# A change to a kernel

A Trainium2 kernel in raw Bass. Each change is traced through the code before it is run; then its result is given, and at the end why.

## The inputs

From the reference program:

~~~python
D_MODEL = 1024
BATCH = 1
SEQ = 512
DEPTH = 1
NSA_HEADS = 8
NSA_KV_HEADS = 2
NSA_GROUP = NSA_HEADS // NSA_KV_HEADS
HEAD_DIM = 64
CMP_BLOCK = 32
CMP_STRIDE = 16
CMP_HIDDEN = 256
SEL_BLOCK = 64
SEL_TOPK = 8
WINDOW = 256
WIN_QBLOCK = 128
FORCE_SCORE = 1.0e4
RET_HEADS = 4
RET_QK_DIM = 64
RET_V_DIM = 128
RET_CHUNK = 128
D_FF = 4 * D_MODEL
ROPE_THETA = 10000.0
EPS = 1e-6
NEG_INF = -1.0e30
NSA_Q_DIM = NSA_HEADS * HEAD_DIM
NSA_KV_DIM = NSA_KV_HEADS * HEAD_DIM
NSA_GATE_DIM = 3 * NSA_HEADS
RET_QK_WIDTH = RET_HEADS * RET_QK_DIM
RET_V_WIDTH = RET_HEADS * RET_V_DIM
MIX_WIDTH = NSA_Q_DIM + RET_V_WIDTH
IN_SIZES = [NSA_Q_DIM, NSA_KV_DIM, NSA_KV_DIM, NSA_KV_DIM, NSA_KV_DIM, NSA_KV_DIM, NSA_KV_DIM,
            NSA_GATE_DIM, RET_QK_WIDTH, RET_QK_WIDTH, RET_V_WIDTH, RET_V_WIDTH]
IN_WIDTH = sum(IN_SIZES)
MLSTM_HEADS = 4
MLSTM_WIDTH = D_MODEL
MLSTM_VDIM = MLSTM_WIDTH // MLSTM_HEADS
MLSTM_QKDIM = MLSTM_VDIM // 2
MLSTM_CONV = 4
MLSTM_CHUNK = 64
def setup_inputs(seed=0):
    out = dict(first_inputs(seed))
    for name, value in second_inputs(seed + 1).items():
        if name != "x":
            out[name + "_2"] = value
    return out
def setup_inputs(seed=0):
    import zlib
    import numpy as np
    out = dict(_drawn_inputs(seed))
    spreads = {}
    factors = {'q_norm_w': 8.0,
     'k_norm_w': 8.0,
     'cmp_pe_k': 30.894,
     'cmp_pe_v': 7.093,
     'ret_norm_w': 3.652}
    for name, (base, spread) in spreads.items():
        noise = np.random.default_rng([zlib.crc32(name.encode()), seed]).standard_normal(out[name].shape)
        drawn = base * np.exp(spread * noise) if base else spread * noise
        out[name] = __import__('jax').numpy.asarray(drawn.astype(out[name].dtype))
    for name, factor in factors.items():
        out[name] = (out[name] * factor).astype(out[name].dtype)
    return out
~~~

## The kernel

This version passes the check below. Parts that the changes do not touch are left out, as marked.

~~~python
import math
from contextlib import ExitStack
import numpy as np
import concourse.bass as bass
from concourse import mybir
F32 = mybir.dt.float32
F32R = mybir.dt.float32r
ALU = mybir.AluOpType
ACT = mybir.ActivationFunctionType
AX = mybir.AxisListType.X
P = 128
S = 512
NT = S // P
D = 1024
DC = D // P
# ... lines 16 to 33 left out
VALUES = {"va": (3, 280, [[0, 1, 2, 3, 4], [5, 6, 7]]), "rv": (4, 512, [[0, 1, 2, 3], [4, 5, 6, 7]])}
# ... lines 35 to 45 left out
    for at, name in ((12, "rv"), (2, "va")):
# ... lines 47 to 87 left out
CON = {}
# ... lines 89 to 104 left out
    put("eps", np.tile([[RMS_EPS, LN_EPS]], (P, 1)))
# ... lines 106 to 120 left out
def build(nc, d, out):
    ctx = ExitStack()
    with ctx:
        sems = {}
        def sem(name):
            if name not in sems:
                sems[name] = ctx.enter_context(nc.semaphore(name))
            return sems[name]
# ... lines 129 to 134 left out
        def at(name, shape, off, dt=F32):
            return nc.alloc_sbuf_tensor_at(name, shape, dt, offset=off)
# ... lines 137 to 149 left out
        offX = region(16384)
        X = at("X", [P, NT, D], offX)
# ... lines 152 to 157 stand in the diff
        st4 = new("st4", [P, NT, 2, 6])
        nmr = new("nmr", [P, NT])
        mv = new("mv", [P, NT, 2])
        sd = new("sd", [P, NT])
        sdx = new("sdx", [P, NT])
        var = new("var", [P, NT])
        tot = new("tot", [P, NT])
        dev = new("dev", [P, NT])
        dd = new("dd", [P, 8])
        AEC = new("AEC", [P, 2, NT, 4])
# ... lines 168 to 176 left out
        ident = c_("ident")
        eps = {"rms": con[:, CON["eps"][0]:CON["eps"][0] + 1], "ln": con[:, CON["eps"][0] + 1:CON["eps"][0] + 2]}
# ... lines 179 to 210 left out
        SUM, MX, NM = (at(n, [P, 64], offS + 256 * i) for i, n in enumerate(("SUM", "MX", "NM")))
# ... lines 212 to 279 left out
        GB = rest("GB", [P, 2, D])
# ... lines 281 to 312 left out
        def full(name):
            pool, b, k = product[name]
            return sem(f"full_{pool}{b}"), k
# ... lines 316 to 324 left out
            def did(self, name):
                self.given[name] = self.given.get(name, 0) + 1
                return self.given[name]
            def due(self, name, k=1):
                self.waited[name] = self.waited.get(name, 0) + k
                return self.waited[name]
        @block.tensor
        def _(pe):
# ... lines 333 to 359 left out
            def gemm_pair(names):
                two = [bank("G") for _ in names]
                for k in range(DC):
                    pe.wait_ge(sem("A_ready"), T.due("A_ready"))
                    for name, (ps, where) in zip(names, two):
                        ins = blocks_of(ps, name, Ahi, Alo, [k])
                        if k == DC - 1:
                            done(ins, name, where)
            def turn(name, srcs, pool="T", width=P, rows=P, cols=P):
                ps, where = bank(pool)
                for i, s in enumerate(srcs):
                    ins = pe.transpose(ps[0:cols, i * width:i * width + rows], s, ident[0:rows, 0:rows])
                done(ins, name, where)
            def normed_rows(s):
                eight = {}
                for i in range(NT):
                    pe.wait_ge(sem("norm_rows"), T.due("norm_rows"))
                    for k in range(DC) if i else (0, 1, 4, 5, 6, 7, 2, 3):
# ... lines 378 to 384 stand in the diff
                g = INDEX[f"{name}.0.0"]
                part = [0]
                def products(ps, q, ks, half, i, k, stop):
                    b = FIRST_BLOCK[g + 2 * half + q] + 4 * (k - ks[0])
# ... lines 389 to 394 left out
                def split_ready(q, ks, half, k):
                    pe.wait_ge(sem("lo_split"), FIRST_BLOCK[g + 2 * half + q] // 4 + k - ks[0] + 1)
# ... lines 397 to 442 left out
            pe.wait_ge(sem("ident_in"), T.due("ident_in", 16))
# ... lines 444 to 450 left out
            def value_runs(name):
                per, cols, split = VALUES[name]
# ... lines 453 to 703 left out
            def run_outputs(half):
# ... lines 705 to 707 left out
                def cols(k):
# ... lines 709 to 824 left out
        def _(act):
            A = Count()
            split = [0]
            def hi_upto(t):
                while split[0] <= min(t, NTILES - 1):
# ... lines 830 to 837 left out
                    act.activation(whi[n % 2][:], raw[n % RAW][:], ACT.Copy).then_inc(sem("hi_split"), 1)
# ... lines 839 to 844 left out
                act.wait_ge(*full(name))
                return bank_of(name)
# ... lines 847 to 862 stand in the diff
                    act.wait_ge(*full(n))
                    ps = bank_of(n)
                    if s < 2:
                        act.activation(Ahi[:, k], ps[:], ACT.Copy, scale=p_(["ln1", "ln2"][s], k))\
                           .then_inc(sem("xT_high"), 1)
                    else:
                        m = (s - 2) * 24 + k
                        act.activation(FN[s][k][:], ps[:], ACT.Identity, scale=mod[:, m + 8:m + 9],
                                       bias=mod[:, m:m + 1]).then_inc(taken(n)[0], 1)
# ... lines 872 to 878 stand in the diff
                    act.wait_ge(sem("mod_ready"), A.due("mod_ready"))
                scaled(s)
            def through(name):
                for half in range(2):
# ... lines 883 to 896 stand in the diff
            def root_of_squares(n):
                if n in NORMED:
# ... lines 899 to 902 left out
                    act.activation(RS[:], ps[:], ACT.Abs_reciprocal_sqrt, bias=eps["rms"]).then_inc(taken(f"ssq_{n}")[0], 1)
            def halves_turned(n):
# ... lines 905 to 910 left out
                for b in range(4):
                    to, fr = 32 * b, 32 * (b ^ 1)
                    ins = act.activation(Fb[r % 2][to:to + 32], F4[r % 4][fr:fr + 32], ACT.Copy)
                ins.then_inc(sem("rot_ready"), 1)
            def branch_values(i):
                act.wait_ge(*full(f"vat{i}"))
                ps = bank_of(f"vat{i}")
                act.activation(VT[:, :, i], ps[:, 0:2 * P].rearrange("p (b c) -> p b c", b=2), ACT.Copy)
                act.activation(GT[:, i], ps[:, 2 * P:2 * P + 24], ACT.Copy).then_inc(taken(f"vat{i}")[0], 1)
            def head_values(i):
                act.wait_ge(*full(f"rvt{i}"))
                act.activation(RV[:, i], bank_of(f"rvt{i}")[:].rearrange("p (h c) -> p h c", h=RET_H), ACT.Copy)\
                   .then_inc(taken(f"rvt{i}")[0], 1)
            def head_spread(h):
                act.wait_ge(sem("rvar_ready"), A.due("rvar_ready"))
                act.activation(sd[:], sd[:], ACT.Sqrt).then_inc(sem("sd_ready"), 1)
            def c_exp(i):
# ... lines 928 to 930 left out
                act.activation(cP[i % 2][:], cS[i % 2][:], ACT.Exp, scale=DH ** -0.5).then_inc(sem("ce_ready"), 1)
# ... lines 932 to 936 left out
            def exps(u):
# ... lines 938 to 941 left out
                act.activation(Pr[u % RING][:, 0:n], sS[u % RING][:, 0:n], ACT.Exp, scale=-1.0,
                                      bias=NM[:, u:u + 1], accum_out=SUM[:, u:u + 1]).then_inc(sem("e_done"), 1)
                act.wait_ge(sem("e_done"), A.did("e_done"))
            for c, n in enumerate(WIN):
# ... lines 946 to 977 left out
                if n in NORMED:
# ... lines 979 to 981 left out
                    act.activation(f[:], ps[:], ACT.Copy).then_inc(taken(n)[0], 1)
                elif n in ROPED:
                    act.activation(f[:], ps[:], ACT.Copy).then_inc(taken(n)[0], 1)
                elif n == "vc":
                    act.activation(VC[:], ps[:], ACT.Copy).then_inc(taken(n)[0], 1)
# ... lines 987 to 1040 left out
            act.activation(sd[:], sd[:], ACT.Sqrt).then_inc(sem("sd_ready"), 1)
# ... lines 1042 to 1123 left out
            def head_decay(h):
                act.wait_ge(sem("nb_ready"), A.due("nb_ready"))
                nb = bank_of(f"nb{h}")
                for j in range(NT):
                    n = S - j * P
                    if n > P:
                        ins = act.activation(E[h % 2][:, TRI[j] + P:TRI[j] + n], nb[:, (j + 1) * P:S], ACT.Exp,
                                             bias=AEC[:, 0, j, h:h + 1])
                    if j == NT - 2:
                        ins.then_inc(taken(f"nb{h}")[0], 1)
                    act.activation(E[h % 2][:, TRI[j]:TRI[j] + P], NBd[:, j, :], ACT.Exp,
                                          bias=AEC[:, 0, j, h:h + 1]).then_inc(sem("e_ready"), 1)
# ... lines 1136 to 1144 left out
                act.activation(sd[:], sd[:], ACT.Sqrt).then_inc(sem("sd_ready"), 1)
                act.wait_ge(sem("sd_ready"), A.did("sd_ready"))
            def head_rows(h):
# ... lines 1148 to 1150 left out
                for i in range(NT):
                    n = f"mn{h}.{i}"
                    act.activation(H[:, i, :], bank_of(n)[:, 0:ML_DV], ACT.Identity, scale=sd[:, i:i + 1],
                                   bias=nmr[:, i:i + 1]).then_inc(taken(n)[0], 1)
# ... lines 1155 to 1173 left out
            for k, name in enumerate(SPILLED + [""]):
# ... lines 1175 to 1179 left out
                if name:
# ... lines 1181 to 1184 left out
                    act.activation(stage[k % 3][:], ps[:], ACT.Sigmoid if kind == "om" else ACT.Identity,
                                   bias=p_(f"b_{kind}", n)).then_inc(taken(name)[0], 1)
# ... lines 1187 to 1189 left out
                if k == 1:
                    act.wait_ge(sem("if_d"), A.due("if_d"))
                    act.activation(gr[0][32:36], gr[0][32:36], ACT.Exp, scale=-1.0).then_inc(sem("act_step"), 1)
                    act.wait_ge(sem("act_step"), A.did("act_step"))
                    act.activation(gr[0][32:36], gr[0][32:36], ACT.Ln, bias=1.0).then_inc(sem("if_a"), 1)
                    act.wait_ge(sem("if_a"), A.did("if_a"))
                if k == 4:
                    act.wait_ge(sem("if_d"), A.due("if_d"))
                    act.activation(gr[0][0:4], IF[32:36], ACT.Copy).then_inc(sem("if_a"), 1)
# ... lines 1199 to 1205 left out
                if k == 10:
                    act.wait_ge(*full("aec"))
                    ps = bank_of("aec")
                    act.activation(AEC[:].rearrange("p a b c -> p (a b c)"), ps[:, 0:32], ACT.Copy).then_inc(taken("aec")[0], 1)
# ... lines 1210 to 1238 left out
            for n in range(DC):
                for x, nm, fn, bias in [(1, "gv", ACT.Copy, None), (2, "gg", ACT.Sigmoid, None),
                                        (0, "md", ACT.Copy, None)]:
# ... lines 1242 to 1247 left out
                    kw = {"bias": p_(bias, n)} if bias else {}
# ... lines 1249 to 1254 left out
            def spread_of(i):
                act.wait_ge(sem("mean_ready"), A.due("mean_ready"))
# ... lines 1257 to 1264 stand in the diff
                root(i + 1, 2)
                normed_row(i, 3)
# ... lines 1267 to 1269 left out
            normed_row(NT - 1, 3)
            scaled(3)
            for g, kg in enumerate(FF2_GROUPS):
                for j in range(kg):
# ... lines 1274 to 1276 left out
                    act.activation(FV[:], ps[:], ACT.Copy).then_inc(taken(f"fv{g}.{j}")[0], 1)
                    ps = take(f"fg{g}.{j}")
                    act.activation(GP[:, 2:2 + S], ps[:], ACT.Copy).then_inc(taken(f"fg{g}.{j}")[0], 1)
# ... lines 1280 to 1286 left out
        def _(pool):
            def low_parts(a, b):
                with pool.Fori(0, (b - a) // 2) as pair:
                    for slot in range(2):
                        pool.wait_ge(sem("hi_split"), pair * 2 + (a + slot + 1))
                        for q in range(4):
                            part = slice(512 * q, 512 * q + 512)
                            pool.tensor_tensor(wlo[slot][:, part], raw[slot][:, part], rd(whi[slot][:, part]),
                                               ALU.subtract).then_inc(sem("lo_split"), 1)
            def low_part(t):
                pool.wait_ge(sem("hi_split"), t + 1)
                for q in range(4):
                    part = slice(512 * q, 512 * q + 512)
                    pool.tensor_tensor(wlo[t % 2][:, part], raw[t % RAW][:, part], rd(whi[t % 2][:, part]),
# ... lines 1301 to 1320 left out
            pool.wait_ge(sem("A_ready"), 3 * DC)
# ... lines 1322 to 1324 left out
                low_part(t + 1)
            t = last_tile(INDEX["mix.1.1"]) + 1
# ... lines 1327 to 1333 stand in the diff
                low_part(t + 1)
            low_parts(a, NTILES - NTILES % 2)
# ... lines 1336 to 1338 left out
        def _(dve):
            v = Count()
            tt, ts, stt = dve.tensor_tensor, dve.tensor_scalar, dve.scalar_tensor_tensor
            def half_stats(i, x):
                dve.bn_stats(st4[:, i, x, :], X[:, i, x * S:(x + 1) * S]).then_inc(sem("dve_step"), 1)
                dve.wait_ge(sem("dve_step"), v.did("dve_step"))
            def row_stats(i, rms):
                ins = dve.bn_aggr(mv[:, i, :], st4[:, i].rearrange("p a b -> p (a b)"))
                if rms:
                    ins.then_inc(sem("dve_step"), 1)
                    dve.wait_ge(sem("dve_step"), v.did("dve_step"))
# ... lines 1350 to 1364 stand in the diff
                    if s < 2:
                        dve.wait_ge(sem("xT_high"), v.due("xT_high"))
                        stt(Alo[:, k], bank_of(n)[:], p_(["ln1", "ln2"][s], k), rd(Ahi[:, k]), ALU.mult, ALU.subtract)\
                            .then_inc(taken(n)[0], 1)
                        dve.wait_ge(*taken(n))
                        dve.sem_inc(sem("A_ready"), 1)
# ... lines 1371 to 1374 left out
            def add_token(name, half, i, gain=None, alpha=None):
                n = f"{name}.{half}t{i}"
                dve.wait_ge(*full(n))
                ps = bank_of(n)
                x = X[:, i, half * S:(half + 1) * S]
                if gain is None:
                    if alpha is None:
                        ins = tt(x, x, ps[:], ALU.add)
                    else:
                        ins = stt(x, x, alpha, ps[:], ALU.mult, ALU.add)
                    ins.then_inc(taken(n)[0], 1)
                    dve.wait_ge(*taken(n))
                else:
                    t = G8[2]
                    tt(t[:], ps[:], gain[:, half * S:(half + 1) * S], ALU.mult).then_inc(taken(n)[0], 1)
# ... lines 1390 to 1392 left out
                    else:
                        ins = stt(x, x, alpha, t[:], ALU.mult, ALU.add)
                    ins.then_inc(sem("dve_step"), 1)
                    dve.wait_ge(sem("dve_step"), v.did("dve_step"))
# ... lines 1397 to 1406 left out
                dve.tensor_copy(hi, f).then_inc(sem("dve_step"), 1)
                dve.wait_ge(sem("dve_step"), v.did("dve_step"))
                tt(lo, f, rd(hi), ALU.subtract).then_inc(sem(name), 1)
                dve.wait_ge(sem(name), v.did(name))
            dve.memset(dd[:, 3:4], RMS_EPS)
            dve.memset(dev[:, 0:1], 1.0).then_inc(sem("seed_ready"), 1)
            for i in range(NT):
                dve.wait_ge(sem(f"x_in{i}"), 16)
# ... lines 1415 to 1423 stand in the diff
                dve.wait_ge(*taken(f"ssq_{n}"))
                w = p_("qn") if n[0] == "q" else p_("kn", ["kc", "ks", "kw"].index(n))
                f = F4[ROPED.index(n) % 4]
                stt(f[:], f[:], w, RS[:], ALU.mult, ALU.mult).then_inc(sem("rope_in"), 1)
                dve.wait_ge(sem("rope_in"), v.did("rope_in"))
                dve.sem_inc(sem("rs_used"), 1)
# ... lines 1430 to 1437 left out
                tt(o, f[:], rope[:, 0], ALU.mult).then_inc(sem("dve_step"), 1)
                dve.wait_ge(sem("rot_ready"), r + 1)
                tt(turned_[:], turned_[:], rope[:, 1], ALU.mult).then_inc(sem("dve_step"), 1)
                v.did("dve_step")
                dve.wait_ge(sem("dve_step"), v.did("dve_step"))
                tt(o, o, turned_[:], ALU.add).then_inc(sem("roped"), 1)
                dve.wait_ge(sem("roped"), v.did("roped"))
            def blocks_of(w):
                src, pe_ = ((kc2, "pek"), (vc2, "pev"))[w]
                view = src[:].rearrange("p g (n l) -> p l g n", l=16)
                for half in range(2):
# ... lines 1449 to 1473 left out
                dve.tensor_reduce(m8[0][:], c[:], AX, ALU.max).then_inc(sem("dve_step"), 1)
                dve.wait_ge(sem("dve_step"), v.did("dve_step"))
                tt(c[:], c[:], m8[0][:].unsqueeze(2).to_broadcast([P, HEADS, NCMP_PAD]), ALU.subtract).then_inc(sem("cs_ready"), 1)
                dve.wait_ge(sem("cs_ready"), v.did("cs_ready"))
            def cmp_probs(i):
# ... lines 1479 to 1481 left out
                dve.tensor_reduce(m8[1][:], c[:], AX, ALU.add).then_inc(sem("dve_step"), 1)
                dve.wait_ge(sem("dve_step"), v.did("dve_step"))
                dve.reciprocal(m8[2][:], m8[1][:]).then_inc(sem("dve_step"), 1)
                dve.wait_ge(sem("dve_step"), v.did("dve_step"))
                tt(m8[3][:], m8[2][:], GT[:, i, 0:8], ALU.mult)
                tt(c[:], c[:], m1, ALU.mult).then_inc(sem("dve_step"), 1)
                dve.wait_ge(sem("dve_step"), v.did("dve_step"))
                tt(c[:], c[:], m8[3][:].unsqueeze(2).to_broadcast([P, HEADS, NCMP_PAD]), ALU.mult).then_inc(sem("cp_ready"), 1)
                dve.wait_ge(sem("cp_ready"), v.did("cp_ready"))
            def decayed(k):
                for j in range(NT):
                    for h in (2 * k, 2 * k + 1):
# ... lines 1494 to 1500 left out
                        dve.sem_inc(sem("rw_ready"), 1)
# ... lines 1502 to 1514 left out
                dve.bn_stats(st4[:, NT - 1, 0, :], ps[:, (NT - 1) * P:]).then_inc(sem("dve_step"), 1)
                dve.wait_ge(sem("dve_step"), v.did("dve_step"))
                for i in range(NT - 1):
                    dve.bn_aggr(mv[:, i, :], st4[:, i, 0, :])
                dve.bn_aggr(mv[:, NT - 1, :], st4[:, NT - 1, 0, :]).then_inc(sem("dve_step"), 1)
                dve.wait_ge(sem("dve_step"), v.did("dve_step"))
                ts(sd[:], mv[:, :, 1], RMS_EPS, None, ALU.add).then_inc(sem("rvar_ready"), 1)
                dve.wait_ge(sem("rvar_ready"), v.did("rvar_ready"))
                dve.wait_ge(sem("sd_ready"), v.due("sd_ready"))
                dve.reciprocal(sd[:], sd[:]).then_inc(sem("dve_step"), 1)
                dve.wait_ge(sem("dve_step"), v.did("dve_step"))
# ... lines 1526 to 1549 left out
            for c in range(3, 13):
# ... lines 1551 to 1553 left out
                else:
                    dve.wait_ge(*taken(n))
                    dve.sem_inc(sem("rope_in"), 1)
# ... lines 1557 to 1591 left out
            def inverse(u):
                dve.wait_ge(sem("e_done"), u + 2)
                dve.reciprocal(MX[:, u:u + 2], SUM[:, u:u + 2]).then_inc(sem("inverse_ready"), 1)
# ... lines 1595 to 1602 left out
            def mixed(i):
# ... lines 1604 to 1606 left out
                cols = slice(i * P, (i + 1) * P)
                dve.tensor_copy(Bhi[:, 0:4, cols], o4).then_inc(sem("dve_step"), 1)
                dve.wait_ge(sem("dve_step"), v.did("dve_step"))
                tt(Blo[:, 0:4, cols], o4, rd(Bhi[:, 0:4, cols]), ALU.subtract).then_inc(taken(f"o{i}")[0], 1)
# ... lines 1611 to 1620 left out
            for c in range(4):
                dve.sem_inc(sem("B_ready"), 1)
# ... lines 1623 to 1631 left out
            dve.sem_inc(sem("mix_done"), 1)
            def rows_of(name, s):
                for i in range(NT):
                    add_token(name, 0, i)
                    half_stats(i, 0)
                for i in range(NT):
# ... lines 1638 to 1644 stand in the diff
            ada = [0]
            def ada_tile():
                t = ada[0]
# ... lines 1648 to 1659 left out
            def s5_angles():
                dve.wait_ge(sem("s5_a"), v.due("s5_a"))
                tt(c16(1), lre, c16(0), ALU.mult).then_inc(sem("dve_step"), 1)
                dve.wait_ge(sem("dve_step"), v.did("dve_step"))
                tt(c16(2), lim, c16(0), ALU.mult).then_inc(sem("s5_d"), 1)
                dve.wait_ge(sem("s5_d"), v.did("s5_d"))
                ts(c16(8), c16(2), 1.0 / (2 * math.pi), ROUND, ALU.mult, ALU.add).then_inc(sem("dve_step"), 1)
                dve.wait_ge(sem("dve_step"), v.did("dve_step"))
                ts(c16(8), c16(8), ROUND, None, ALU.subtract).then_inc(sem("dve_step"), 1)
                dve.wait_ge(sem("dve_step"), v.did("dve_step"))
# ... lines 1670 to 1672 left out
                for k in (c1, c2, c3):
                    stt(c16(2), c16(8), -k, c16(2), ALU.mult, ALU.add).then_inc(sem("dve_step"), 1)
                    dve.wait_ge(sem("dve_step"), v.did("dve_step"))
                ts(c16(5), c16(2), math.pi - 1e-6, -math.pi + 1e-6, ALU.min, ALU.max).then_inc(sem("dve_step"), 1)
                dve.wait_ge(sem("dve_step"), v.did("dve_step"))
                stt(c16(6), c16(5), -1.0, c16(5), ALU.mult, ALU.max).then_inc(sem("dve_step"), 1)
                dve.wait_ge(sem("dve_step"), v.did("dve_step"))
                ts(c16(6), c16(6), -1.0, math.pi / 2, ALU.mult, ALU.add).then_inc(sem("s5_d"), 1)
                dve.wait_ge(sem("s5_d"), v.did("s5_d"))
            def s5_factors():
                dve.wait_ge(sem("s5_a"), v.due("s5_a", 3))
                tt(ar1, mag, co, ALU.mult).then_inc(sem("dve_step"), 1)
                dve.wait_ge(sem("dve_step"), v.did("dve_step"))
                ts(ar1, ar1, 1.0, None, ALU.subtract).then_inc(sem("dve_step"), 1)
                dve.wait_ge(sem("dve_step"), v.did("dve_step"))
                tt(ai, mag, si, ALU.mult).then_inc(sem("dve_step"), 1)
                dve.wait_ge(sem("dve_step"), v.did("dve_step"))
                tt(den, lre, lre, ALU.mult).then_inc(sem("dve_step"), 1)
                dve.wait_ge(sem("dve_step"), v.did("dve_step"))
                tt(t1, lim, lim, ALU.mult).then_inc(sem("dve_step"), 1)
                dve.wait_ge(sem("dve_step"), v.did("dve_step"))
                tt(den, den, t1, ALU.add).then_inc(sem("dve_step"), 1)
                dve.wait_ge(sem("dve_step"), v.did("dve_step"))
                dve.reciprocal(den, den).then_inc(sem("dve_step"), 1)
                dve.wait_ge(sem("dve_step"), v.did("dve_step"))
                for z, (a, b_, op) in ((zr, (ar1, ai, ALU.add)), (zi, (ai, ar1, ALU.subtract))):
                    tt(t1, a, lre, ALU.mult).then_inc(sem("dve_step"), 1)
                    dve.wait_ge(sem("dve_step"), v.did("dve_step"))
                    tt(t2, b_, lim, ALU.mult).then_inc(sem("dve_step"), 1)
                    dve.wait_ge(sem("dve_step"), v.did("dve_step"))
                    tt(z, t1, t2, op).then_inc(sem("dve_step"), 1)
                    dve.wait_ge(sem("dve_step"), v.did("dve_step"))
                    tt(z, z, den, ALU.mult).then_inc(sem("dve_step"), 1)
                    dve.wait_ge(sem("dve_step"), v.did("dve_step"))
                dve.tensor_copy(pw[:, 0, 0], co).then_inc(sem("dve_step"), 1)
                dve.wait_ge(sem("dve_step"), v.did("dve_step"))
                dve.tensor_copy(pw[:, 0, 1], si).then_inc(sem("dve_step"), 1)
                dve.wait_ge(sem("dve_step"), v.did("dve_step"))
            def s5_squares(m0, m1):
                for m in range(m0, m1):
                    tt(t1, pw[:, m, 0], pw[:, m, 0], ALU.mult).then_inc(sem("dve_step"), 1)
                    dve.wait_ge(sem("dve_step"), v.did("dve_step"))
                    tt(t2, pw[:, m, 1], pw[:, m, 1], ALU.mult).then_inc(sem("dve_step"), 1)
                    dve.wait_ge(sem("dve_step"), v.did("dve_step"))
                    tt(pw[:, m + 1, 0], t1, t2, ALU.subtract).then_inc(sem("dve_step"), 1)
                    dve.wait_ge(sem("dve_step"), v.did("dve_step"))
                    tt(t1, pw[:, m, 0], pw[:, m, 1], ALU.mult).then_inc(sem("dve_step"), 1)
                    dve.wait_ge(sem("dve_step"), v.did("dve_step"))
                    ts(pw[:, m + 1, 1], t1, 2.0, None, ALU.mult).then_inc(sem("dve_step"), 1)
                    dve.wait_ge(sem("dve_step"), v.did("dve_step"))
            def step():
                return sem("dve_step"), v.did("dve_step")
# ... lines 1725 to 1734 left out
                    tt(w_, a_i, q_r, ALU.mult).then_inc(sem("dve_step"), 1)
                    dve.wait_ge(*step())
                    tt(o_r, o_r, u, ALU.subtract)
                    tt(o_i, o_i, w_, ALU.add).then_inc(sem("dve_step"), 1)
# ... lines 1739 to 1742 left out
                tt(apw[:, 1, 1, :], mag, si, ALU.mult).then_inc(sem("dve_step"), 1)
# ... lines 1744 to 1749 left out
                    tt(dst, src, src, ALU.mult).then_inc(sem("dve_step"), 1)
                    dve.wait_ge(*step())
                dve.tensor_copy(dec[:], t1.unsqueeze(2).to_broadcast([P, S5_PAIRS, RUN])).then_inc(sem("dve_step"), 1)
# ... lines 1753 to 1755 left out
                dve.memset(stab[:, :, 0:1], 0.0).then_inc(sem("dve_step"), 1)
# ... lines 1757 to 1762 left out
                tt(b1, bri[0][:], zib, ALU.mult).then_inc(sem("dve_step"), 1)
# ... lines 1764 to 1994 left out
            def weighted(h):
                for j in range(NT):
# ... lines 1997 to 2003 left out
                    dve.sem_inc(sem("mw_ready"), 1)
            def values_out(h):
                for i in range(NT):
# ... lines 2007 to 2009 left out
                    ts(dd[:, i:i + 1], den_, -1.0, AEC[:, 1, i, h:h + 1], ALU.mult, ALU.max).then_inc(sem("dve_step"), 1)
# ... lines 2011 to 2015 left out
                dve.reciprocal(dd[:, 4:8], dd[:, 4:8]).then_inc(sem("dve_step"), 1)
# ... lines 2017 to 2019 left out
                dve.bn_aggr(mv[:, NT - 1, :], st4[:, NT - 1, 0, :]).then_inc(sem("dve_step"), 1)
                dve.wait_ge(sem("dve_step"), v.did("dve_step"))
                tt(sd[:], mv[:, :, 1], dd[:, 4:8], ALU.mult).then_inc(sem("dve_step"), 1)
                dve.wait_ge(sem("dve_step"), v.did("dve_step"))
                tt(sd[:], sd[:], dd[:, 4:8], ALU.mult).then_inc(sem("dve_step"), 1)
                dve.wait_ge(sem("dve_step"), v.did("dve_step"))
                ts(sd[:], sd[:], LN_EPS, None, ALU.add).then_inc(sem("rvar_ready"), 1)
                dve.wait_ge(sem("rvar_ready"), v.did("rvar_ready"))
                dve.wait_ge(sem("sd_ready"), v.due("sd_ready"))
                dve.reciprocal(sd[:], sd[:]).then_inc(sem("dve_step"), 1)
                dve.wait_ge(sem("dve_step"), v.did("dve_step"))
                tt(sd[:], sd[:], dd[:, 4:8], ALU.mult).then_inc(sem("dve_step"), 1)
                dve.wait_ge(sem("dve_step"), v.did("dve_step"))
                stt(nmr[:], mv[:, :, 0], -1.0, sd[:], ALU.mult, ALU.mult).then_inc(sem("hf_ready"), 1)
                dve.wait_ge(sem("hf_ready"), v.did("hf_ready"))
            def head_out(h):
                dve.wait_ge(sem(f"so_in{h % 2}"), v.due(f"so_in{h % 2}", 32))
                for c in range(2):
# ... lines 2038 to 2040 left out
                    stt(Fb[c][:], ps[:], p_("mg", k), SO[h % 2][:, c], ALU.mult, ALU.mult).then_inc(taken(f"hT{h}.{c}")[0], 1)
                    dve.wait_ge(*taken(f"hT{h}.{c}"))
                    dve.sem_inc(sem("hf_out"), 1)
                dve.sem_inc(sem("so_used"), 1)
# ... lines 2045 to 2068 left out
            dve.sem_inc(sem("heads_done"), 1)
            for n in range(DC):
# ... lines 2071 to 2080 left out
                dve.sem_inc(sem("g8_free"), 1)
# ... lines 2082 to 2084 left out
                if n >= 5:
                    gate_tile(n - 5, [0] if n < 7 else [1], G1b)
            def centred(i):
# ... lines 2088 to 2112 stand in the diff
            for i in range(NT):
                add_token("mix", 0, i, None, ALPHA)
                half_stats(i, 0)
            dve.wait_ge(sem("gb_in"), v.due("gb_in", 32))
            for i in range(NT):
# ... lines 2118 to 2130 stand in the diff
            for g, kg in enumerate(FF2_GROUPS):
                for j in range(kg):
                    k = g * 8 + j
                    dve.wait_ge(*taken(f"fg{g}.{j}"))
                    ts(FG[:], GP[:, 0:S], p_("fcw", 3 * k), p_("fcb", k), ALU.mult, ALU.add).then_inc(sem("dve_step"), 1)
                    dve.wait_ge(sem("dve_step"), v.did("dve_step"))
                    stt(FG[:], GP[:, 1:1 + S], p_("fcw", 3 * k + 1), FG[:], ALU.mult, ALU.add).then_inc(sem("dve_step"), 1)
                    dve.wait_ge(sem("dve_step"), v.did("dve_step"))
                    stt(FG[:], GP[:, 2:2 + S], p_("fcw", 3 * k + 2), FG[:], ALU.mult, ALU.add).then_inc(sem("fc_ready"), 1)
# ... lines 2140 to 2144 left out
                    dve.sem_inc(sem("fb_done"), 1)
# ... lines 2146 to 2155 left out
                for i in range(NT):
                    add_token(f"fd{g}", 1, i, G2b if g < 2 else None, ALPHA if g == 0 else None)
                    if g == 2:
# ... lines 2159 to 2165 stand in the diff
            L = Count()
            def tiles(a, b):
                pairs = (b - a) // 2
# ... lines 2169 to 2183 left out
            for i in range(NT):
                sp.dma_start(X[:, i, :], xv[i]).then_inc(sem(f"x_in{i}"), 16)
                if i == 0:
                    sp.dma_start(ident, d["con"][:, 0:P]).then_inc(sem("ident_in"), 16)
            tiles(0, 1)
            sp.dma_start(par[:], d["par"]).then_inc(sem("par_in"), 16)
            tiles(1, 2)
# ... lines 2191 to 2197 stand in the diff
            sp.wait_ge(*taken("vc"))
            sp.wait_ge(sem("roped"), 1)
            for t, src in ((kc2, K[:, 0]), (vc2, VC[:])):
# ... lines 2201 to 2212 left out
            for i in range(NT):
                sp.dma_start(X[:, i, :], xv[i]).then_inc(sem("x_again"), 16)
            n_out = last_tile(INDEX["wout.1.1"]) + 2
            tiles(n_win, n_out)
            sp.wait_ge(sem("mix_done"), L.due("mix_done"))
            sp.dma_start(cB[:], d["c"].partition_broadcast(P)).then_inc(sem("cB_in"), 16)
            for k in range(DC):
                sp.wait_ge(*full(f"xT1.{k}"))
            sp.dma_start(wif[:], d["wif"].rearrange("p (k n) -> p k n", k=DC)).then_inc(sem("wif_in"), 16)
# ... lines 2222 to 2249 left out
            sp.wait_ge(sem("u_out"), L.due("u_out", 64))
# ... lines 2251 to 2253 left out
            sp.wait_ge(sem("krows_ready"), L.due("krows_ready"))
# ... lines 2255 to 2265 left out
            sp.wait_ge(sem("y_out"), L.due("y_out", 16 * STEPS))
# ... lines 2267 to 2287 left out
            sp.wait_ge(sem("heads_done"), L.due("heads_done"))
            n_mix = last_tile(INDEX["mix.1.1"]) + 2
            for n in range(DC):
# ... lines 2291 to 2294 left out
                if n == 2:
                    sp.wait_ge(sem("gain_out"), L.due("gain_out", 32))
                    sp.dma_start(G1b[:], gain_rows[0].partition_broadcast(P)).then_inc(sem("gain_in"), 16)
                elif n in (3, 4):
                    sp.dma_start(GB[:, n - 3], d[("ln1g", "ln1b")[n - 3]].partition_broadcast(P))\
                      .then_inc(sem("gb_in"), 16)
            tiles(n_heads + DC, n_mix)
            sp.wait_ge(sem("gb_used"), L.due("gb_used"))
            for x, nm in enumerate(("ln2g", "ln2b")):
                sp.dma_start(GB[:, x], d[nm].partition_broadcast(P)).then_inc(sem("gb_in"), 16)
            tiles(n_mix, n_mix + 2)
            for k in range(DC):
                sp.wait_ge(*full(f"xT3.{k}"))
# ... lines 2308 to 2317 stand in the diff
    part = {n: w["w_in"][:, off[i]:off[i + 1]] for i, n in enumerate(
        ["q", "kc", "vc", "ks", "vs", "kw", "vw", "gate", "rq", "rk", "rv", "rg"])}
# ... lines 2320 to 2322 left out
    heads = w["w_out"][0:512].reshape(GROUPS, REP, DH, D).transpose(1, 0, 2, 3).reshape(512, D)
    mixed_rows = np.concatenate([heads, w["w_out"][512:]], 0)
    def cols(a, n):
        return a[:, n * P:(n + 1) * P]
    def of(name):
        head, _, rest_ = name.partition(".")
        if head in VALUES:
            out_ = []
            for k in VALUES[head][2][int(rest_)]:
                rows = slice(k * P, (k + 1) * P)
                if head == "va":
                    out_ += [part["vs"][rows], part["vw"][rows],
                             np.concatenate([part["gate"][rows], np.zeros((P, P - 24), np.float32)], 1)]
                else:
                    out_ += [part["rv"][rows, h * P:(h + 1) * P] for h in range(RET_H)]
            out_ += [np.zeros((P, P), np.float32)] * (TILE_BLOCKS - len(out_))
            return np.concatenate(out_, 0)
        if name in ("kc", "vc", "ks", "kw"):
            return part[name]
# ... lines 2342 to 2349 left out
        if name[:2] in ("wo", "dn", "mi", "fd"):
            base, half, q = name.split(".")
            half, ks = int(half), token_pieces(6 if base == "fd2" else 8, int(half))[int(q)]
# ... lines 2353 to 2381 left out
def lay_out(inputs):
# ... lines 2383 to 2391 left out
    cols = {
# ... lines 2393 to 2444 left out
~~~

## The check

Each version is built for the chip and then run in the instruction-level simulator with its race detector on. The run must end, and the outputs must be finite and agree with the reference within bounds. A version can fail by a data race, a semaphore race, a deadlock, NaN or inf, wrong values, a read of memory that it has not written, or a refusal by the build. The simulator fills memory that was never written with NaN and refuses most reads of bytes that still belong to an earlier tile.

## Change 1, to the kernel above

~~~diff
--- before.py
+++ after.py
@@ -152,6 +152,7 @@
         offY = region(16384)
         Y = at("Y", [P, DC, S], offY)
         N = at("N", [P, NT, D], offY)
+        DG = at("DG", [P, NT, P], offY)
         con = new("con", [P, NCON])
         par = new("par", [P, NPAR])
         mod = new("mod", [P, 48])
@@ -378,7 +379,13 @@
                         if i == 0:
                             eight[k] = bank("GGOOTTTT"[k])
                         ps, where = eight[k]
-                        ins = pe.transpose(ps[:, i * P:(i + 1) * P], N[:, i, k * P:(k + 1) * P], ident)
+                        if s < 2:
+                            ins = pe.matmul(ps[:, i * P:(i + 1) * P], X[:, i, k * P:(k + 1) * P], DG[:, i, :],
+                                            start=True, stop=True)
+                        else:
+                            if i == NT - 1 and k == DC // 2:
+                                pe.wait_ge(sem("norm_end"), T.due("norm_end"))
+                            ins = pe.transpose(ps[:, i * P:(i + 1) * P], N[:, i, k * P:(k + 1) * P], ident)
                         if i == NT - 1:
                             done(ins, f"xT{s}.{k}", where)
             def token_gemm(name, hi, lo, kn, ready, before=None, by_rows=False):
@@ -847,16 +854,16 @@
             def root(i, s):
                 act.wait_ge(sem("var_ready"), A.due("var_ready"))
                 v_, e_ = (var[:, i:i + 1], "rms") if s < 2 else (mv[:, i, 1:2], "ln")
-                act.activation(sdx[:, i:i + 1], v_, ACT.Sqrt, bias=eps[e_] if s else dd[:, 3:4])\
-                   .then_inc(sem("sd_ready"), 1)
+                act.activation(sdx[:, i:i + 1], v_, ACT.Abs_reciprocal_sqrt, bias=eps[e_] if s else dd[:, 3:4])\
+                   .then_inc(sem("root_ready" if s < 2 else "sd_ready"), 1)
+            def row_diagonal(i):
+                act.wait_ge(sem("root_ready"), A.did("root_ready"))
+                act.activation(DG[:, i, :], ident, ACT.Copy, scale=sdx[:, i:i + 1]).then_inc(sem("norm_rows"), 1)
             def normed_row(i, s):
                 act.wait_ge(sem("rstd_ready"), A.due("rstd_ready"))
-                if s < 2:
-                    ins = act.activation(N[:, i, :], X[:, i, :], ACT.Copy, scale=sd[:, i:i + 1])
-                else:
-                    ins = act.activation(N[:, i, :], X[:, i, :], ACT.Identity, scale=sd[:, i:i + 1],
-                                         bias=nmr[:, i:i + 1])
-                ins.then_inc(sem("norm_rows"), 1)
+                cols = slice(0, D if i < NT - 1 else D // 2)
+                act.activation(N[:, i, cols], X[:, i, cols], ACT.Identity, scale=(sdx if s == 2 else sd)[:, i:i + 1],
+                               bias=nmr[:, i:i + 1]).then_inc(sem("norm_rows"), 1)
             def scaled(s):
                 for k in range(DC):
                     n = f"xT{s}.{k}"
@@ -872,7 +879,10 @@
             def normed_out(s, more=None):
                 for i in range(NT):
                     root(i, s)
-                    normed_row(i, s)
+                    if s < 2:
+                        row_diagonal(i)
+                    else:
+                        normed_row(i, s)
                     if i == 0:
                         hi_upto(more)
                 if s == 2:
@@ -883,14 +893,13 @@
                     for q in range(2):
                         hi_upto(last_tile(INDEX[f"{name}.{half}.{q}"]))
             act.wait_ge(sem("seed_ready"), A.due("seed_ready"))
-            act.activation(tot[:, 0:1], dev[:, 0:1], ACT.Sqrt)
+            act.activation(tot[:, 0:1], dev[:, 0:1], ACT.Abs_reciprocal_sqrt)
+            act.wait_ge(sem("ident_in"), A.due("ident_in", 16))
             for i in range(NT):
                 root(i, 0)
-                if i:
-                    normed_row(i - 1, 0)
+                row_diagonal(i)
                 if i == 2:
                     hi_upto(0)
-            normed_row(NT - 1, 0)
             act.wait_ge(sem("par_in"), A.due("par_in", 16))
             scaled(0)
             act.wait_ge(sem("con_in"), A.due("con_in", 16))
@@ -1257,8 +1266,8 @@
                 act.activation(N[:, i, :], X[:, i, :], ACT.Square, bias=tot[:, i:i + 1],
                                accum_out=dev[:, i:i + 1]).then_inc(sem("dev_ready"), 1)
                 act.wait_ge(sem("dev_ready"), A.did("dev_ready"))
-                act.activation(sdx[:, i:i + 1], dev[:, i:i + 1], ACT.Sqrt, scale=1.0 / D, bias=eps["ln"])\
-                   .then_inc(sem("sd_ready"), 1)
+                act.activation(sd[:, i:i + 1], dev[:, i:i + 1], ACT.Abs_reciprocal_sqrt, scale=1.0 / D,
+                               bias=eps["ln"]).then_inc(sem("sd_ready"), 1)
             root(0, 2)
             for i in range(NT - 1):
                 spread_of(i)
@@ -1327,7 +1336,7 @@
             low_parts(a, t - t % 2)
             if t % 2:
                 low_part(t - 1)
-            pool.wait_ge(sem("x_final"), NT)
+            pool.wait_ge(sem("second_scaled"), 1)
             low_part(t)
             a = t + 1 + (t + 1) % 2
             if a > t + 1:
@@ -1350,15 +1359,15 @@
                     ins = stt(var[:, i:i + 1], mv[:, i, 0:1], mv[:, i, 0:1], mv[:, i, 1:2], ALU.mult, ALU.add)
                 ins.then_inc(sem("var_ready"), 1)
                 dve.wait_ge(sem("var_ready"), v.did("var_ready"))
-            def row_scale(i, rms):
+            def row_offset(i):
                 dve.wait_ge(sem("sd_ready"), v.due("sd_ready"))
-                ins = dve.reciprocal(sd[:, i:i + 1], sdx[:, i:i + 1])
-                if not rms:
-                    ins.then_inc(sem("dve_step"), 1)
-                    dve.wait_ge(sem("dve_step"), v.did("dve_step"))
-                    ins = stt(nmr[:, i:i + 1], mv[:, i, 0:1], -1.0, sd[:, i:i + 1], ALU.mult, ALU.mult)
-                ins.then_inc(sem("rstd_ready"), 1)
+                stt(nmr[:, i:i + 1], mv[:, i, 0:1], -1.0, sdx[:, i:i + 1], ALU.mult, ALU.mult)\
+                    .then_inc(sem("rstd_ready"), 1)
                 dve.wait_ge(sem("rstd_ready"), v.did("rstd_ready"))
+            def row_end(scale):
+                i = NT - 1
+                ts(N[:, i, S:], X[:, i, S:], scale[:, i:i + 1], nmr[:, i:i + 1], ALU.mult, ALU.add)\
+                    .then_inc(sem("norm_end"), 1)
             def all_parts(s):
                 for k in range(DC):
                     n = f"xT{s}.{k}"
@@ -1415,9 +1424,6 @@
                 half_stats(i, 0)
                 half_stats(i, 1)
                 row_stats(i, True)
-                if i:
-                    row_scale(i - 1, True)
-            row_scale(NT - 1, True)
             dve.wait_ge(sem("par_in"), v.due("par_in", 16))
             all_parts(0)
             def normed(n):
@@ -1638,7 +1644,10 @@
                     add_token(name, 1, i)
                     half_stats(i, 1)
                     row_stats(i, s < 2)
-                    row_scale(i, s < 2)
+                    if s == 2:
+                        row_offset(i)
+                if s == 2:
+                    row_end(sdx)
                 all_parts(s)
             dve.wait_ge(sem("x_again"), v.due("x_again", 64))
             rows_of("wout", 1)
@@ -2088,25 +2097,21 @@
                 x = X[:, i, :]
                 stt(x, x, mv[:, i, 0:1], GB[:, 0], ALU.subtract, ALU.mult).then_inc(sem("dve_step"), 1)
                 dve.wait_ge(sem("dve_step"), v.did("dve_step"))
-            def inverse_root(i):
-                dve.wait_ge(sem("sd_ready"), v.due("sd_ready"))
-                dve.reciprocal(sd[:, i:i + 1], sdx[:, i:i + 1]).then_inc(sem("dve_step"), 1)
-                dve.wait_ge(sem("dve_step"), v.did("dve_step"))
             def gained(i):
                 x = X[:, i, :]
-                stt(x, x, sd[:, i:i + 1], GB[:, 1], ALU.mult, ALU.add).then_inc(sem("x_final"), 1)
-                dve.wait_ge(sem("x_final"), v.did("x_final"))
+                for part in (slice(0, S), slice(S, D)) if i == NT - 1 else (slice(0, D),):
+                    stt(x[:, part], x[:, part], sdx[:, i:i + 1], GB[:, 1, part], ALU.mult, ALU.add)\
+                        .then_inc(sem("x_final"), 1)
+                    dve.wait_ge(sem("x_final"), v.did("x_final"))
             def again(i):
                 x = X[:, i, :]
-                dve.scalar_tensor_tensor(x, x, sd[:, i:i + 1], GB[:, 1], ALU.mult, ALU.add,
+                dve.scalar_tensor_tensor(x, x, sdx[:, i:i + 1], GB[:, 1], ALU.mult, ALU.add,
                                          accum_out=tot[:, i:i + 1]).then_inc(sem("x_final"), 1)
                 dve.wait_ge(sem("x_final"), v.did("x_final"))
                 ts(tot[:, i:i + 1], tot[:, i:i + 1], -1.0 / D, None, ALU.mult).then_inc(sem("mean_ready"), 1)
                 dve.wait_ge(sem("mean_ready"), v.did("mean_ready"))
             def again_scale(i):
                 dve.wait_ge(sem("sd_ready"), v.due("sd_ready"))
-                dve.reciprocal(sd[:, i:i + 1], sdx[:, i:i + 1]).then_inc(sem("dve_step"), 1)
-                dve.wait_ge(sem("dve_step"), v.did("dve_step"))
                 tt(nmr[:, i:i + 1], tot[:, i:i + 1], sd[:, i:i + 1], ALU.mult).then_inc(sem("rstd_ready"), 1)
                 dve.wait_ge(sem("rstd_ready"), v.did("rstd_ready"))
             gate_tile(3, [1], G1b)
@@ -2118,13 +2123,15 @@
                 add_token("mix", 1, i, None, ALPHA)
                 half_stats(i, 1)
                 row_stats(i, False)
+                centred(i)
                 if i:
                     again_scale(i - 1)
-                centred(i)
-                inverse_root(i)
+                dve.wait_ge(sem("sd_ready"), v.due("sd_ready"))
                 again(i)
             dve.sem_inc(sem("gb_used"), 1)
             again_scale(NT - 1)
+            row_end(sd)
+            dve.sem_inc(sem("second_scaled"), 1)
             all_parts(3)
             dve.memset(GP[:, 0:2], 0.0).then_inc(sem("dve_step"), 1)
             dve.wait_ge(sem("dve_step"), v.did("dve_step"))
@@ -2159,7 +2166,7 @@
                         half_stats(i, 1)
                         row_stats(i, False)
                         centred(i)
-                        inverse_root(i)
+                        dve.wait_ge(sem("sd_ready"), v.due("sd_ready"))
                         gained(i)
         @block.sync
         def _(sp):
@@ -2191,7 +2198,8 @@
             sp.dma_start(con[:, P:NCON], d["con"][:, P:NCON]).then_inc(sem("con_in"), 16)
             sp.dma_start(w1[0][:], d["w1k"].rearrange("p (a b) -> p a b", a=16)).then_inc(sem("w1_in"), 16)
             tiles(2, 3)
-            sp.wait_ge(sem("norm_rows"), L.due("norm_rows", NT))
+            for k in range(DC):
+                sp.wait_ge(*full(f"xT0.{k}"))
             sp.dma_start(rope[:], d["rope"].rearrange("p (a b) -> p a b", a=2)).then_inc(sem("rope_tab"), 16)
             tiles(3, 4)
             sp.dma_start(w1[1][:], d["w1v"].rearrange("p (a b) -> p a b", a=16)).then_inc(sem("w1_in"), 16)
@@ -2308,10 +2316,14 @@
             sp.dma_start(G2b[:], gain_rows[1].partition_broadcast(P)).then_inc(sem("gain_in"), 16)
             tiles(n_mix + 2, NTILES)
             ov = out.rearrange("(i p) n -> i p n", p=P)
-            for i in range(NT):
+            for i in range(NT - 1):
                 sp.wait_ge(sem("x_final"), NT + i + 1)
                 sp.dma_start(ov[i], X[:, i, :]).then_inc(sem("out_done"), 16)
-            sp.wait_ge(sem("out_done"), 16 * NT)
+            for half in range(2):
+                cols = slice(half * S, half * S + S)
+                sp.wait_ge(sem("x_final"), 2 * NT + half)
+                sp.dma_start(ov[NT - 1][:, cols], X[:, NT - 1, cols]).then_inc(sem("out_done"), 16)
+            sp.wait_ge(sem("out_done"), 16 * (NT + 1))
 def stream_weights(w):
     sizes = [512] + [128] * 6 + [24, 256, 256, 512, 512]
     off = np.concatenate([[0], np.cumsum(sizes)])
~~~

### Trace

1. Hunks in order.
- `DG` [P, NT, P] fp32, 2 KiB per partition, placed at `offY` over `N` and `Y`.
- PE: for s<2, a matmul of an `X` block with `DG`; for s≥2, a `norm_end` wait at i=3, k=4.
- ACT `root`: inverse root straight into `sdx`, on `root_ready` (s<2) or `sd_ready`. New `row_diagonal`. `normed_row` stops at column 512 for row 3.
- `normed_out` and the s=0 loop: `row_diagonal`, plus an ACT `ident_in` wait.
- `spread_of` writes `sd`. Pool waits for `second_scaled`.
- DVE: `row_scale` goes; `row_offset` and `row_end` arrive; the s=0 scales go.
- `rows_of`, `gained`, `again`, `again_scale` and the two `centred` loops change.
- SP: rope waits for `full(xT0.k)`. The output is stored in five DMAs.

2. Arithmetic of the matmul. With lhsT `X[:, i, kP:(k+1)P]` and rhs `DG[:, i, :]`, out[f, t] = sum over p of X[p, f]·DG[p, t]. DG is ident times `sdx[p]`, so out is X[t, f]·rstd[t], in columns i·128 to i·128+127. Those are the transpose's columns. Both operands are fp32 SBUF, and the 128 output columns stay inside one bank. The off-diagonal entries are 0·finite = 0, so no NaN starts here.

3. Do four `start=True` matmuls in one bank lose data? The Trainium skill's PSUM page says that such a flag clears has_written bits over the bank and quadrants, but not data. Each group is one matmul and never accumulates, so columns 0..383 survive the i=3 matmul.

4. DG's first bytes. ACT waits `ident_in` at 16 (`A.due("ident_in", 16)`), and the DMA of `con[:, 0:P]` gives 16. `root(0, 0)` writes `sdx[:, 0:1]` and increments `root_ready`; `row_diagonal(0)` waits for `A.did` = 1. Row 3 waits for 4, and s=1 waits for 5..8. Each did goes with exactly one increment. `norm_rows` then reaches 1..4 and PE's dues match. X reaches PE through DMA, `x_in{i}`, `var_ready`, ACT, `norm_rows`. In s=1 DVE waits for each `add_token` result before the statistics, so that chain holds as well.

5. Can a later tenant overwrite DG or X while PE still reads? X is now read until the last i=3 matmul. The old `norm_rows` wait before rope would not cover that, but SP now waits for all eight `full(xT0.k)`, and each is signalled by its i=3 matmul. ACT finishes `scaled(0)` only after every full, and DVE's `all_parts(0)` waits for all eight `xT_high`. In s=1 the same two functions cover both engines, and X holds the residual. DG[:, 1..3] falls inside `N[:, 0, :]`, already taken by ACT at row 0 before. The other tenants' placement is among the left-out lines; no printed line writes there early.

6. Does the new SP wait close a cycle? xT0 needs x_in, ident_in, var_ready, root_ready, and ACT's `hi_upto(0)`, which needs tile 0. Tiles 0, 1 and 2, par and con are issued before the wait, so nothing for xT0 lies behind it.

7. `sd_ready` count. Rows for s=0 and s=1 formerly gave 4 increments and took 4 DVE dues each; both sides are gone. ACT's later `A.did("sd_ready")` waits each follow their own increment, and the total is never below the number of dids. There is no starvation.

8. s=2. ACT: `root(i, 2)` gives `sd_ready`; DVE `row_offset(i)` waits, writes nmr = -mean·`sdx`, and gives `rstd_ready`; ACT writes N with scale `sdx`, bias `nmr`. For i=3 ACT writes columns 0..511 and DVE's `row_end(sdx)` writes 512..1023. They are disjoint. `ts` takes two fp32 [P,1] scalars with mult and add, legal on DVE. `row_end` follows `rstd_ready` at i=3, so nmr has landed.

9. Does PE read the second half too soon? For i=3 k runs 0..7 in order, and k=4 starts at column 512. It waits for `norm_end` due 1 at s=2 and due 2 at s=3; DVE gives one each time. Rows 0..2 are whole from ACT.

10. s=3 order. ACT increments `sd_ready` as root0, spread0, root1, spread1, root2, spread2, root3, then the last spread (its call is in left-out lines). DVE waits at i=0 for root0; at i=1 `again_scale(0)` takes spread0, then the inline wait takes root1; at i=3 spread2, root3; after the loop `again_scale(3)` takes spread3. They pair one for one. Moving `centred(i)` ahead touches only X[:, i] and reads `mv[:, i, 0:1]`, which `row_stats` waited for. ACT reads `mv[:, i, 1:2]` only.

11. `spread_of(3)` writes all of `N[:, 3, :]` as scratch, the second half included. Does it collide with `row_end(sd)`? ACT waits for `dev_ready` before the rsqrt that gives `sd_ready`; DVE waits for that, then `rstd_ready`, then runs `row_end`. The scratch write is finished, and sd column 3 has landed.

12. `second_scaled` is raised by `dve.sem_inc` without a wait on `norm_end`. The increment may come before `row_end` completes. Pool then runs `low_part(t)`, reading raw and whi and writing wlo; neither N nor X is touched, so early arrival harms nothing. Could the later gate hang? Tiles through `last_tile(mix.1.1)` are split before it, and mix needs no more. The three left-out ACT lines near `spread_of` could request further hi tiles; no printed line does so before `spread_of(3)`.

13. `x_final`: `again` gives 1..4; `gained` gives 5, 6, 7, then 8 and 9 for row 3's halves. SP waits 5, 6, 7, then 8 (half 0) and 9 (half 1). Column ranges match. `out_done` totals 5·16 = 80 = 16·(NT+1). In `gained`, `GB[:, 1, part]` matches x's part, and `sdx` follows the inline wait. The final ACT producer is left out; the old `inverse_root` read `sdx` on the same semaphore, which fits `root`.

14. Values: each old sqrt plus reciprocal pair in the changed norm paths becomes one `Abs_reciprocal_sqrt` with the same bias; `spread_of` keeps scale 1/D. The function is already used in `root_of_squares`. Its inputs are positive: variance or mean square plus eps, and the seed 1.0. Retention and mLSTM still write `sd` by `Sqrt` with their own reciprocals, so no value is inverted twice in the printed lines.

15. Weighing: no fault found. The riskiest new access is PE reading X directly while rope is to be loaded; the `full(xT0.k)` waits on SP close it. Next is the split last row, closed by `norm_end` at k=4. What remains is the left-out overlays and the left-out ACT lines near the Pool gate. The forecast is a pass.

Verdict before the run: it passes the check (chance of passing: 83 in 100).

### Result

The version passed the check. It also gave the right result on a Trainium2 chip.

## Why change 1 passed

A near version failed with a data race:

~~~text
RaceCondition: Single-core race (core 0)
READ(sdx_70) without proper synchronization with prior op WRITE(sdx_70) which is Activation instruction #239, but this READ is only synchronized with Activation instructions through #238.
Prior Instruction I-8639 : ACT Activation wait:S[var_ready]>=5 out=[dt.float32@sdx_70_set:[[4, 128], [1, 1]]] in=[dt.float32@var_71_set:[[4, 128], [1, 1]], dt.float32@con_63_set+896:[[898, 128], [1, 1]], 1, 0] func=ActivationFunctionType.Abs_reciprocal_sqrt  update:S[sd_ready]++1
[cut]
~~~

From that version to this one:

~~~diff
--- before.py
+++ after.py
@@ -856,7 +856,7 @@
                 v_, e_ = (var[:, i:i + 1], "rms") if s < 2 else (mv[:, i, 1:2], "ln")
                 act.activation(sdx[:, i:i + 1], v_, ACT.Abs_reciprocal_sqrt, bias=eps[e_] if s else dd[:, 3:4])\
-                   .then_inc(sem("sd_ready"), 1)
+                   .then_inc(sem("root_ready" if s < 2 else "sd_ready"), 1)
             def row_diagonal(i):
-                act.wait_ge(sem("sd_ready"), A.did("sd_ready"))
+                act.wait_ge(sem("root_ready"), A.did("root_ready"))
                 act.activation(DG[:, i, :], ident, ACT.Copy, scale=sdx[:, i:i + 1]).then_inc(sem("norm_rows"), 1)
             def normed_row(i, s):
@@ -1425,5 +1425,4 @@
                 half_stats(i, 1)
                 row_stats(i, True)
-                v.due("sd_ready")
             dve.wait_ge(sem("par_in"), v.due("par_in", 16))
             all_parts(0)
@@ -1648,6 +1647,4 @@
                     if s == 2:
                         row_offset(i)
-                    else:
-                        v.due("sd_ready")
                 if s == 2:
                     row_end(sdx)
~~~

The easiest place to break was the handoff on ACT from `root` to `row_diagonal`. `root` writes `sdx[:, i:i + 1]`, and the next activation reads it as `scale`. Here `root` increments `root_ready` when `s < 2`, and the printed code increments that semaphore nowhere else. `A.did("root_ready")` therefore asks for 1 to 4 at s=0 and 5 to 8 at s=1, and each wait needs exactly the write just issued.

In the near version both lines used `sd_ready`. `head_spread` also increments `sd_ready`, with no printed `A.did` beside it. After four s=0 rows and even one such increment the semaphore holds 5. The s=1 row 0 wait asks for only 5, so it passes before its own `root` completes. The message fits. The writer waits `S[var_ready]>=5`, updates `sd_ready`, and is Activation #239, while the reader is synchronized only through #238. The reader is not named; it is likely the `DG` activation.

The rule is in the code and message: a threshold made by counting one's own steps orders them only if every increment is counted. The Trainium skill's Vector engine page adds that program order alone is not enough: a ScalarE accumulator output used as the next op's `scale` was measured stale.

Two other new handoffs also hold: SP's `full(xT0.k)` waits before `rope`, and `norm_end` before k=4.

The trace in hindsight. The forecast was right. Step 4 decided it: `root_ready` runs 1 to 4 and then 5 to 8, one increment per `A.did`. Step 7 tested `sd_ready` only for starvation. Its "never below the number of dids" leaves open a wait met too early, which is the near version's fault, and step 15 ranked other accesses as riskiest. The remaining weak `A.did("sd_ready")` after the `sd` root raised no race. Steps 5, 10 and 12 rested partly on left-out lines: the overlays at `offY`, the last spread call, and ACT's requests near the Pool gate. The simulator pass settles these for its check. The separate chip result shows right output there too, including the accuracy of `Abs_reciprocal_sqrt` that step 14 left unmeasured.

To carry over. When a change adds a same-engine wait whose threshold counts only its own steps, list every increment of that semaphore up to that point: extra increments cannot starve the wait, but they let it pass before the write it should cover.
